# A change to a kernel

A Trainium2 kernel in Tile for eight cores. Each change is traced through the code before it is run; then its result is given, and at the end why.

## The inputs

From the reference program:

~~~python
D_MODEL = 1024
BATCH = 1
SEQ = 512
DEPTH = 1
CONV_DIM = 512
CONV_WIDTH = 31
GLA_HEADS = 4
GLA_DK = 128
GLA_DV = 256
GLA_LOWRANK = 16
GLA_TAU = 16.0
GLA_CHUNK = 64
QK_DIM = GLA_HEADS * GLA_DK
V_DIM = GLA_HEADS * GLA_DV
N_BRANCH = 2
N_GROUPS = 4
EXPERTS_PER_GROUP = 8
N_EXPERTS = N_GROUPS * EXPERTS_PER_GROUP
TOP_K = 2
D_EXPERT = 512
EPS = 1e-6
N_MOD = 6
IN_SIZES = (2 * CONV_DIM, QK_DIM, QK_DIM, V_DIM, V_DIM, GLA_LOWRANK, N_BRANCH * D_MODEL)
IN_DIM = 2 * CONV_DIM + 2 * QK_DIM + 2 * V_DIM + GLA_LOWRANK + N_BRANCH * D_MODEL
kernel_name = "hybrid_conv_gla_hmoe_adaln_block"
_drawn_inputs = setup_float32
def setup_float32(seed: int = 0) -> dict:
    key = jax.random.key(0)
    ks = jax.random.split(key, 32)
    f32 = jnp.float32
    L, D = DEPTH, D_MODEL
    def nrm(k, shape, scale):
        return jax.random.normal(k, shape, f32) * scale
    def gain(k, shape):
        return 1.0 + 0.05 * jax.random.normal(k, shape, f32)
    return {
        "x": jax.random.normal(ks[0], (BATCH, SEQ, D), f32),
        "c": jax.random.normal(ks[1], (BATCH, D), f32),
        "w_ada": nrm(ks[2], (L, D, N_MOD * D), 0.5 * D ** -0.5),
        "b_ada": nrm(ks[3], (L, N_MOD * D), 0.02),
        "g_norm1": gain(ks[4], (L, D)),
        "w_in": nrm(ks[5], (L, D, IN_DIM), D ** -0.5),
        "w_dw": nrm(ks[6], (L, CONV_WIDTH, 1, CONV_DIM), CONV_WIDTH ** -0.5),
        "b_dw": nrm(ks[7], (L, CONV_DIM), 0.02),
        "g_conv_ln": gain(ks[8], (L, CONV_DIM)),
        "b_conv_ln": nrm(ks[9], (L, CONV_DIM), 0.02),
        "w_conv_pw": nrm(ks[10], (L, CONV_DIM, D), CONV_DIM ** -0.5),
        "b_conv_pw": nrm(ks[11], (L, D), 0.02),
        "w_a2": nrm(ks[12], (L, GLA_LOWRANK, QK_DIM), GLA_LOWRANK ** -0.5),
        "b_a2": nrm(ks[13], (L, QK_DIM), 0.02),
        "g_gla_norm": gain(ks[14], (L, V_DIM)),
        "w_gla_o": nrm(ks[15], (L, V_DIM, D), V_DIM ** -0.5),
        "w_out": nrm(ks[16], (L, D, D), D ** -0.5),
        "g_norm2": gain(ks[17], (L, D)),
        "w_router_g": nrm(ks[18], (L, D, N_GROUPS), D ** -0.5),
        "b_router_g": nrm(ks[19], (L, N_GROUPS), 0.01),
        "w_router_e": nrm(ks[20], (L, D, N_EXPERTS), D ** -0.5),
        "b_router_e": nrm(ks[21], (L, N_EXPERTS), 0.01),
        "w1": nrm(ks[22], (L, N_EXPERTS, D, D_EXPERT), D ** -0.5),
        "w3": nrm(ks[23], (L, N_EXPERTS, D, D_EXPERT), D ** -0.5),
        "w2": nrm(ks[24], (L, N_EXPERTS, D_EXPERT, D), D_EXPERT ** -0.5),
        "w_ada_f": nrm(ks[25], (D, 2 * D), 0.5 * D ** -0.5),
        "b_ada_f": nrm(ks[26], (2 * D,), 0.02),
        "g_final": gain(ks[27], (D,)),
    }
def setup_float32(seed=0):
    import zlib
    import numpy as np
    out = dict(_drawn_inputs(seed))
    spreads = {}
    factors = {'b_ada': 3.148,
     'g_norm1': 4.174,
     'b_dw': 8.0,
     'g_conv_ln': 6.823,
     'b_conv_ln': 23.778,
     'b_conv_pw': 23.677,
     'b_a2': 8.0,
     'g_gla_norm': 7.477,
     'g_norm2': 3.353,
     'b_router_g': 8.0,
     'b_router_e': 31.064}
    for name, (base, spread) in spreads.items():
        noise = np.random.default_rng([zlib.crc32(name.encode()), seed]).standard_normal(out[name].shape)
        drawn = base * np.exp(spread * noise) if base else spread * noise
        out[name] = __import__('jax').numpy.asarray(drawn.astype(out[name].dtype))
    for name, factor in factors.items():
        out[name] = (out[name] * factor).astype(out[name].dtype)
    return out
def setup_inputs():
    return {k: jnp.asarray(v).astype(jnp.bfloat16) for k, v in setup_float32(0).items()}
~~~

## The kernel

This version passes the check below.

~~~python
import numpy as np
import concourse.bass as bass
import concourse.tile as tile
from concourse import mybir
F32, F16, BF = mybir.dt.float32, mybir.dt.float16, mybir.dt.bfloat16
AF = mybir.ActivationFunctionType
OP = mybir.AluOpType
G8 = [list(range(8))]
ALL = ("core_a", "core_b", "hbm")
D, S, CAP = 1024, 512, 64
EPS = 1e-6
def input_shard_spec():
    return {
        "c": (None, ALL),
        "w_ada": (None, ALL, None),
        "w_ada_f": (ALL, None),
        "w_dw": (None, None, None, ALL),
        "b_dw": (None, ALL),
        "g_conv_ln": (None, ALL),
        "b_conv_ln": (None, ALL),
        "w_conv_pw": (None, None, ALL),
        "b_conv_pw": (None, ALL),
        "w_a2": (None, None, ("core_a", "core_b")),
        "b_a2": (None, ("core_a", "core_b")),
        "g_gla_norm": (None, ALL),
        "w_gla_o": (None, None, ALL),
        "w1": (None, ALL, None, None),
        "w3": (None, ALL, None, None),
        "w2": (None, ALL, None, None),
    }
def _pack(cols, dt):
    off, parts, o = {}, [], 0
    for k, v in cols.items():
        off[k] = (o, v.shape[1])
        o += v.shape[1]
        parts.append(v)
    return np.concatenate(parts, 1).astype(dt), off
def _consts():
    i = np.arange(128)
    r, c = i[:, None], i[None, :]
    sel = np.zeros((128, 4))
    sel[np.arange(32), np.arange(32) % 4] = 1
    selv = np.zeros((128, 12))
    for p in range(96):
        j, g = p % 12 // 3, p % 3
        selv[p, 4 * g + j] = 1
    sst = np.zeros((128, 2))
    sst[np.arange(16), np.arange(16) % 2] = 1
    a = {
        "ident": np.eye(128),
        "triu": (r <= c) * (-1 / 16.0),
        "rev": (r > c) * (-1 / 16.0),
        "mask": (r <= c) * 1.0,
        "ones": np.ones((128, 128)),
        "mean": np.full((128, 32), 1.0 / 512),
        "sel": sel,
        "selv": selv,
        "sst": sst,
        "dident": (r % 64 == np.arange(64)[None, :]) * 1.0,
        "pos": np.tile((np.arange(64)[:, None] < np.arange(64)[None, :]) * 1.0, (2, 2)),
        "iota": np.tile(np.arange(1, CAP + 1)[None, :], (128, 1)),
    }
    b = {
        "pair": (r % 64 == c % 64) * 1.0,
        "e16": (r == 16) * 1.0,
        "eps": np.full((128, 1), EPS),
    }
    return _pack(a, np.float16), _pack(b, np.float32)
class Pin:
    def __init__(self, eng, tc):
        self._e, self._tc = eng, tc
    def __getattr__(self, n):
        f = getattr(self._e, n)
        def g(*a, **k):
            r = f(*a, **k)
            if hasattr(r, "ins"):
                self._tc.keep_in_program_order(r)
            return r
        return g
def kernel(tc: tile.TileContext, ins: dict, outs: list) -> None:
    nc = tc.nc
    V, A, T, P, SP = (Pin(e, tc) for e in (nc.vector, nc.scalar, nc.tensor, nc.gpsimd, nc.sync))
    out = outs[0]
    (cA_, oA), (cB_, oB) = _consts()
    cAd = nc.inline_tensor(cA_, name="cAd")
    cBd = nc.inline_tensor(cB_, name="cBd")
    pid = nc.sync.partition_id()
    head = pid // 2
    oth = head * 4 + 1 - pid
    with (
        tc.sbuf_pool(name="sb", bufs=1) as sb,
        tc.psum_pool(name="ps", bufs=1) as pp,
        nc.allow_non_contiguous_dma(reason="small vectors and column slices"),
        nc.allow_low_precision(reason="fp16 operands"),
    ):
        def t(shape, dt, name, tag=None, bufs=1):
            return sb.tile(shape, dt, name=name, tag=tag or name, bufs=bufs)
        def tmp(name, p=128, dt=F32):
            return sb.tile([p, 512], dt, name=name, tag="tmp", bufs=8)
        def ps(shape, dt=F32, name="p"):
            return pp.tile(shape, dt, name=name, tag="ps", bufs=8)
        loads = []
        def ld(out_, in_, window=4):
            r_ = SP.dma_start(out=out_, in_=in_)
            if window and len(loads) >= window:
                tc.add_manual_dep(r_.ins, loads[-window].ins.name, mybir.DependencyInfo(mybir.DependencyClass.Sync, mybir.DependencyReason.DATA), reason="paced")
            loads.append(r_)
            return r_
        modr = t([32, 512], F16, "modr")
        modr2 = t([96, 512], F16, "modr2")
        lnr = t([16, 512], F16, "lnr")
        oga = t([128, 8, 512], F16, "oga")
        ogr = oga[:]
        yr = [oga[:, 4 * i:4 * i + 4].rearrange("p a (b f) -> p (a b) f", b=2).bitcast(BF) for i in range(2)]
        zall = t([128, 8, 512], F16, "zall")
        u2r = zall[:]
        fr = [zall[:, 4 * i:4 * i + 4].rearrange("p a (b f) -> p (a b) f", b=2).bitcast(BF) for i in range(2)]
        mTr = t([128, 8, 64], F16, "mTr")
        cbr = t([128, 8, 4], F32, "cbr")
        shared = [modr, modr2, lnr, oga, zall, mTr, cbr]
        cA = t(list(cA_.shape), F16, "cA")
        cB = t(list(cB_.shape), F32, "cB")
        kA = {k: cA[:, o:o + n] for k, (o, n) in oA.items()}
        kB = {k: cB[:, o:o + n] for k, (o, n) in oB.items()}
        ident, ones = kA["ident"], kA["ones"]
        x_sb = t([128, 4, 1024], BF, "x_sb", tag="w1_2")
        csb = t([128, 1], BF, "csb")
        wa1 = t([128, 2048], BF, "wa1", tag="w3_3")
        b16 = t([20, 512], BF, "b16")
        vt = t([32, 128], BF, "vt")
        wa1p = t([128, 8, 32], BF, "wa1p")
        wa2f = t([128, 128], BF, "wa2f")
        V.memset(vt[:], 0.0)
        V.memset(wa1p[:], 0.0)
        V.memset(wa2f[:], 0.0)
        zp = t([128, 544], F16, "zp")
        V.memset(zp[:, 0:32], 0.0)
        A.dma_start(out=csb[:], in_=ins["c"].rearrange("o (p f) -> (o p) f", p=128))
        A.dma_start(out=wa1[:], in_=ins["w_ada"][0, :, 0:2048])
        A.dma_start(out=cA[:], in_=cAd[:])
        A.dma_start(out=cB[:], in_=cBd[:])
        for i in range(4):
            ld(x_sb[:, i], ins["x"][0, 128 * i:128 * i + 128, :], 0)
        w_in = ins["w_in"]
        def win(c0, n):
            return w_in[0, :, bass.ds(c0, n)].rearrange("(k p) f -> p k f", p=128)
        wqk = t([128, 8, 256], BF, "wqk", tag="w2_1")
        wv = t([128, 8, 256], BF, "wv", tag="w3_1")
        wcr = t([128, 2, 8, 128], BF, "wcr")
        wcg, wr_ = wcr[:, 0], wcr[:, 1]
        wgt = t([128, 8, 256], BF, "wgt", tag="w1_3")
        ld(wa1p[:, :, 0:16], win(4096, 16), 0)
        ld(wqk[:, :, 0:128], win(head * 128 + 1024, 128), 0)
        ld(vt[0:8, :], ins["g_norm1"].rearrange("o (k p) -> (o k) p", p=128), 0)
        ld(b16[0:12, :], ins["b_ada"].rearrange("o (k f) -> (o k) f", f=512), 0)
        for j in range(4):
            P.dma_start(out=wa2f[32 * j:32 * j + 16, :], in_=ins["w_a2"][0])
        P.dma_start(out=wa2f[16:17, :], in_=ins["b_a2"][:, :])
        P.dma_start(out=vt[8:9, :], in_=ins["g_gla_norm"][:, :])
        P.dma_start(out=vt[9:10, :], in_=ins["b_conv_pw"][:, :])
        ld(wqk[:, :, 128:256], win(head * 128 + 1536, 128))
        ld(wcg[:, :, 0:64], win(pid * 64, 64))
        ld(wcg[:, :, 64:128], win(pid * 64 + 512, 64))
        ld(wv[:, :, 0:128], win(pid * 128 + 2048, 128))
        ld(wv[:, :, 128:256], win(oth * 128 + 2048, 128))
        ld(wr_, win(pid * 128 + 3072, 128))
        cc_cm = tc.collective(replica_groups=G8, shared_outs=[x_[:] for x_ in shared], sems=14)
        cc = cc_cm.__enter__()
        sems = iter(cc.sems)
        def gather(dst, src, pat):
            s = next(sems)
            inc = cc.remote_dma_broadcast_einops(dst, src, remote_sem=s, repeat=pat)
            cc.wait_inc(s, inc, acquire=[dst])
        def a2a(dst, src, pat):
            s = next(sems)
            inc = cc.remote_dma_broadcast_einops(dst, src, remote_sem=s, rearrange=pat)
            cc.wait_inc(s, inc, acquire=[dst])
        P.dma_start(out=vt[10:11, 0:64], in_=ins["b_dw"][:, :])
        P.dma_start(out=vt[11:12, 0:64], in_=ins["g_conv_ln"][:, :])
        P.dma_start(out=vt[12:13, 0:64], in_=ins["b_conv_ln"][:, :])
        P.dma_start(out=vt[16:32, 0:64], in_=ins["w_dw"][0, 0:31:2, 0, :])
        P.dma_start(out=vt[17:32, 64:128], in_=ins["w_dw"][0, 1:31:2, 0, :])
        dm = t([1, 8], F32, "dm")
        def table(func):
            A.activation(out=dm[0:1, 0:1], in_=kB["eps"][0:1, :], func=func)
        th = t([128, 1], F32, "cth")
        A.activation(out=th[:], in_=csb[:], func=AF.Tanh, scale=0.5)
        ch = t([128, 1], F32, "chalf")
        V.tensor_scalar(out=ch[:], in0=csb[:], scalar1=0.5, scalar2=None, op0=OP.mult)
        ca = t([128, 1], F32, "ca")
        V.scalar_tensor_tensor(out=ca[:], in0=th[:], scalar=1.0, in1=ch[:], op0=OP.add, op1=OP.mult)
        ca32 = t([128, 32], F16, "ca32")
        V.tensor_copy(out=ca32[:], in_=ca[:].to_broadcast([128, 32]))
        ARS = AF.Abs_reciprocal_sqrt
        def mod_partial(wt, dst):
            pm = ps([128, 512], name="pm")
            for j in range(4):
                T.matmul(pm[32 * j:32 * j + 32, :], lhsT=ca32[:], rhs=wt[:, 512 * j:512 * j + 512], start=True, stop=True, tile_position=(0, 32 * j))
            A.copy(out=dst, in_=pm[:])
        xn = t([128, 4, 1024], F16, "xn", tag="w2_0")
        ssx = t([128, 4], F32, "ssx")
        rsx = t([128, 4], F32, "rsx")
        junk = t([128, 1024], F16, "junk")
        junk2 = t([128, 1024], F16, "junk2")
        sq_a = lambda i: A.activation(out=junk[:], in_=x_sb[:, i], func=AF.Square, accum_out=ssx[:, i:i + 1])
        sq_v = lambda i: V.scalar_tensor_tensor(out=junk2[:], in0=x_sb[:, i], scalar=1.0, in1=x_sb[:, i], op0=OP.mult, op1=OP.mult, accum_out=ssx[:, i:i + 1])
        nrm = lambda a, b: A.activation(out=rsx[:, a:b], in_=ssx[:, a:b], func=ARS, scale=1.0 / D, bias=kB["eps"])
        sq_a(0)
        sq_v(1)
        msrc = tmp("msrc", dt=F16)
        mod_partial(wa1, msrc[:])
        gather(modr[:], msrc[0:128:32, :], "R p f -> S (R p) f")
        nrm(0, 2)
        sq_a(2)
        sq_v(3)
        nrm(2, 4)
        for i in range(4):
            V.tensor_scalar(out=xn[:, i], in0=x_sb[:, i], scalar1=rsx[:, i:i + 1], scalar2=None, op0=OP.mult)
        pvt = ps([128, 32], name="pvt")
        T.matmul(pvt[:], lhsT=vt[:], rhs=ident[0:32, 0:32], start=True, stop=True)
        vT = t([128, 32], F32, "vT")
        V.tensor_copy(out=vT[:], in_=pvt[:])
        g1s, ggl, bpw, bdw, lng, lnb = vT[:, 0:8], vT[:, 8:9], vT[:, 9:10], vT[0:64, 10:11], vT[0:64, 11:12], vT[0:64, 12:13]
        xT = [ps([128, 2, 512], F16, name=f"pt{kk}") for kk in range(4)]
        for i in range(4):
            for k in range(8):
                T.transpose(xT[k // 2][:, k % 2, 128 * i:128 * i + 128], xn[:, i, 128 * k:128 * k + 128], ident)
        pmod = ps([128, 4, 4], name="pmod")
        for i in range(4):
            T.matmul(pmod[:, i, :], lhsT=modr[:, 128 * i:128 * i + 128], rhs=kA["sel"][0:32, :], start=True, stop=False)
            T.matmul(pmod[:, i, :], lhsT=b16[0:4, 128 * i:128 * i + 128], rhs=ident[0:4, 0:4], start=False, stop=True)
        A1 = t([128, 8], F32, "A1")
        sh1 = t([128, 8], F32, "sh1")
        pv = pmod.rearrange("p i j -> p j i")
        V.scalar_tensor_tensor(out=A1[:].rearrange("p (j i) -> p j i", j=2), in0=pv[:, 2:4, :], scalar=1.0, in1=g1s.rearrange("p (j i) -> p j i", j=2), op0=OP.add, op1=OP.mult)
        V.tensor_copy(out=sh1[:].rearrange("p (j i) -> p j i", j=2), in_=pv[:, 0:2, :])
        uT = t([128, 8, 512], F16, "uT")
        for k in range(8):
            src = xT[k // 2][:, k % 2, :]
            if k in (1, 4, 6):
                A.activation(out=uT[:, k], in_=src, func=AF.Identity, scale=A1[:, k:k + 1], bias=sh1[:, k:k + 1])
            else:
                V.tensor_scalar(out=uT[:, k], in0=src, scalar1=A1[:, k:k + 1], scalar2=sh1[:, k:k + 1], op0=OP.mult, op1=OP.add)
        ld(wgt[:, :, 0:128], win(pid * 128 + 4112, 128))
        ld(wgt[:, :, 128:256], win(pid * 128 + 5136, 128))
        wpw = t([64, 8, 128], BF, "wpw")
        wgo = t([128, 8, 128], BF, "wgo")
        xo = t([128, 512], BF, "xo")
        wr = t([128, 8, 36], BF, "wr")
        brr = t([1, 36], BF, "brr")
        wa2x = t([128, 4096], BF, "wa2x", tag="w2_3")
        waf = t([128, 2048], BF, "waf", tag="w3_2")
        wo = [t([128, 4, 1024], BF, f"wo{i}", tag=["w2_2", "w3_3"][i]) for i in range(2)]
        w1t = [t([128, 8, 512], BF, f"w1_{e}") for e in range(2)]
        w3t = [t([128, 8, 512], BF, "w3_0"), None]
        w2t = [None] * 4
        def ld1(tile_, w, e):
            src = ins[w][0, e].rearrange("(k p) f -> p k f", p=128)
            n = src.shape[1] // 4
            for j in range(4):
                ld(tile_[:, n * j:n * j + n], src[:, n * j:n * j + n])
        for j in range(4):
            ld(wa2x[:, 1024 * j:1024 * j + 1024], ins["w_ada"][0, :, 2048 + 1024 * j:3072 + 1024 * j])
        for j in range(2):
            ld(waf[:, 1024 * j:1024 * j + 1024], ins["w_ada_f"][:, 1024 * j:1024 * j + 1024])
        ld(b16[12:16, :], ins["b_ada_f"].rearrange("(k f) -> k f", f=512))
        ld(b16[16:18, :], ins["g_norm2"].rearrange("o (k f) -> (o k) f", f=512))
        ld(b16[18:20, :], ins["g_final"].rearrange("(k f) -> k f", f=512))
        ld(wpw[:], ins["w_conv_pw"][0].rearrange("(r p) f -> p r f", p=64))
        ld(wgo[:], ins["w_gla_o"][0].rearrange("(r p) f -> p r f", p=128))
        for i in range(2):
            for j in range(2):
                ld(wo[i][:, 2 * j:2 * j + 2], ins["w_out"][0, 512 * i + 256 * j:512 * i + 256 * j + 256, :].rearrange("(k p) f -> p k f", p=128))
        for hf in range(2):
            ld(xo[64 * hf:64 * hf + 64, :], ins["x"][0, bass.ds(pid * 64, 64), 512 * hf:512 * hf + 512])
        ld(wr[:, :, 0:4], ins["w_router_g"][0].rearrange("(k p) f -> p k f", p=128))
        ld(wr[:, :, 4:36], ins["w_router_e"][0].rearrange("(k p) f -> p k f", p=128))
        ld(brr[:, 0:4], ins["b_router_g"][:, :])
        ld(brr[:, 4:36], ins["b_router_e"][:, :])
        ld1(w1t[0], "w1", 0)
        ld1(w3t[0], "w3", 0)
        ld1(w1t[1], "w1", 1)
        w3t[1] = t([128, 8, 512], BF, "w3_1b", tag="w3_1")
        ld1(w3t[1], "w3", 1)
        w2t[0] = t([128, 4, 1024], BF, "w2_0b", tag="w2_0")
        ld1(w2t[0], "w2", 0)
        w2t[1] = t([128, 4, 1024], BF, "w2_1b", tag="w2_1")
        ld1(w2t[1], "w2", 1)
        w1t.append(t([128, 8, 512], BF, "w1_2b", tag="w1_2"))
        ld1(w1t[2], "w1", 2)
        w3t.append(t([128, 8, 512], BF, "w3_2b", tag="w3_2"))
        ld1(w3t[2], "w3", 2)
        w1t.append(t([128, 8, 512], BF, "w1_3b", tag="w1_3"))
        ld1(w1t[3], "w1", 3)
        w3t.append(t([128, 8, 512], BF, "w3_3b", tag="w3_3"))
        ld1(w3t[3], "w3", 3)
        w2t[2] = t([128, 4, 1024], BF, "w2_2b", tag="w2_2")
        ld1(w2t[2], "w2", 2)
        w2t[3] = t([128, 4, 1024], BF, "w2_3b", tag="w2_3")
        ld1(w2t[3], "w2", 3)
        def projT(w, c0, name):
            p_ = ps([128, 512], name=name)
            for k in range(8):
                T.matmul(p_[:], lhsT=w[:, k, c0:c0 + 128], rhs=uT[:, k], start=(k == 0), stop=(k == 7))
            return p_
        pa = ps([128, 512], name="pa1")
        for kk in range(2):
            for j in range(4):
                T.matmul(pa[32 * j:32 * j + 32, :], lhsT=wa1p[:, 2 * j + kk, :], rhs=uT[:, 2 * j + kk], start=(kk == 0), stop=(kk == 1), tile_position=(0, 32 * j))
        a1 = t([128, 512], F16, "a1")
        A.activation(out=a1[:], in_=pa[:], func=AF.Identity, bias=kB["e16"])
        table(AF.Softplus)
        pq = projT(wqk, 0, "pq")
        pg = ps([128, 4, 128], name="pg")
        for i in range(4):
            T.matmul(pg[:, i], lhsT=a1[:, 128 * i:128 * i + 128], rhs=wa2f[:], start=True, stop=True)
        ls = t([128, 4, 128], F16, "ls")
        A.activation(out=ls[:], in_=pg[:], func=AF.Softplus, scale=-1.0)
        table(AF.Exp)
        pk = projT(wqk, 128, "pk")
        pb = ps([128, 4, 128], name="pb")
        for i in range(4):
            T.matmul(pb[:, i], lhsT=ls[:, i], rhs=kA["triu"], start=True, stop=True)
        prv = ps([128, 3, 128], name="prv")
        for i in range(3):
            T.matmul(prv[:, i], lhsT=kA["rev"], rhs=ls[:, i], start=True, stop=True)
        bc = tmp("bc")[:].rearrange("p (c i) -> p c i", c=4)
        e1 = tmp("e1")[:].rearrange("p (c i) -> p c i", c=4)
        e2 = tmp("e2")[:].rearrange("p (c i) -> p c i", c=4)
        qe = t([128, 4, 128], F32, "qe")
        ke = t([128, 4, 128], F32, "ke")
        pq3, pk3 = pq.rearrange("p (c i) -> p c i", c=4), pk.rearrange("p (c i) -> p c i", c=4)
        em = t([128, 2, 4], F32, "em")
        bsm = t([128, 4, 1], F32, "bsm")
        V.tensor_copy(out=bsm[:], in_=pb[:, :, 63:64])
        for c2 in (slice(0, 2), slice(2, 4)):
            V.tensor_tensor(out=bc[:, c2], in0=pb[:, c2], in1=bsm[:, c2].to_broadcast([128, 2, 128]), op=OP.subtract)
            V.tensor_scalar(out=bc[:, c2], in0=bc[:, c2], scalar1=40.0, scalar2=-40.0, op0=OP.min, op1=OP.max)
        A.activation(out=em[:, 0].unsqueeze(2), in_=bsm[:], func=AF.Exp)
        A.activation(out=em[:, 1].unsqueeze(2), in_=pb[:, :, 127:128], func=AF.Exp)
        el = tmp("el")[:, 0:384].rearrange("p (c i) -> p c i", c=3)
        A.activation(out=el, in_=prv[:], func=AF.Exp)
        for c2 in (slice(0, 2), slice(2, 4)):
            A.activation(out=e1[:, c2], in_=bc[:, c2], func=AF.Exp)
            A.activation(out=e2[:, c2], in_=bc[:, c2], func=AF.Exp, scale=-1.0)
        pkt = ps([128, 3, 128], name="pkt")
        for i in range(3):
            for k in range(8):
                T.matmul(pkt[:, i], lhsT=uT[:, k, 128 * i:128 * i + 128], rhs=wqk[:, k, 128:256], start=(k == 0), stop=(k == 7))
        klt = t([128, 3, 128], F16, "klt")
        V.tensor_tensor(out=klt[:], in0=pkt[:], in1=el, op=OP.mult)
        for c2 in (slice(0, 2), slice(2, 4)):
            V.scalar_tensor_tensor(out=qe[:, c2], in0=pq3[:, c2], scalar=128 ** -0.5, in1=e1[:, c2], op0=OP.mult, op1=OP.mult)
            V.tensor_tensor(out=ke[:, c2], in0=pk3[:, c2], in1=e2[:, c2], op=OP.mult)
        pc = projT(wcg, 0, "pc")
        sg = tmp("sg", 64)
        A.activation(out=sg[:], in_=pc[64:128, :], func=AF.Tanh, scale=0.5)
        v = t([128, 4, 256], F16, "v")
        for i2 in range(2):
            pvv = ps([128, 2, 256], name="pvv")
            for i in range(2):
                for k in range(8):
                    T.matmul(pvv[:, i], lhsT=uT[:, k, 256 * i2 + 128 * i:256 * i2 + 128 * i + 128], rhs=wv[:, k, :], start=(k == 0), stop=(k == 7))
            A.copy(out=v[:, 2 * i2:2 * i2 + 2], in_=pvv[:])
        V.scalar_tensor_tensor(out=zp[0:64, 30:542], in0=sg[:], scalar=1.0, in1=pc[0:64, :], op0=OP.add, op1=OP.mult)
        P.tensor_copy(out=zp[64:128, 31:543], in_=zp[0:64, 30:542])
        dg = t([128, 16, 64], F16, "dg")
        P.tensor_tensor(out=dg[:], in0=kA["dident"].unsqueeze(1).to_broadcast([128, 16, 64]), in1=vT[:, 16:32].unsqueeze(2).to_broadcast([128, 16, 64]), op=OP.mult)
        idb = t([128, 128], BF, "idb")
        P.tensor_copy(out=idb[:], in_=ident)
        iotaM = t([128, CAP, 32], F16, "iotaM")
        P.tensor_copy(out=iotaM[:], in_=kA["iota"].unsqueeze(2).to_broadcast([128, CAP, 32]))
        pat = ps([128, 4, 128], name="pat")
        for i in range(4):
            T.matmul(pat[:, i], lhsT=ke[:, i], rhs=qe[:, i], start=True, stop=True)
        aT = t([128, 4, 128], F16, "aT")
        V.tensor_tensor(out=aT[:], in0=pat[:], in1=kA["mask"].unsqueeze(1).to_broadcast([128, 4, 128]), op=OP.mult)
        pu = ps([128, 2, 256], name="pu")
        pu2 = ps([128, 256], name="pu2")
        for i in range(3):
            T.matmul(pu[:, i] if i < 2 else pu2[:], lhsT=klt[:, i], rhs=v[:, i], start=True, stop=True)
        Ss = tmp("Ss")[:].rearrange("p (c i) -> p c i", c=2)
        Ts = [tmp(f"Ts{i}")[:, 0:256] for i in range(3)]
        emm, eml = em[:, 0, :], em[:, 1, :]
        A.activation(out=Ts[0], in_=pu[:, 0], func=AF.Copy, scale=emm[:, 1:2])
        u0 = tmp("u0")[:, 0:256]
        V.tensor_copy(out=u0, in_=pu[:, 0])
        V.scalar_tensor_tensor(out=Ss[:, 0], in0=u0, scalar=eml[:, 1:2], in1=pu[:, 1], op0=OP.mult, op1=OP.add)
        A.activation(out=Ts[1], in_=Ss[:, 0], func=AF.Copy, scale=emm[:, 2:3])
        V.scalar_tensor_tensor(out=Ss[:, 1], in0=Ss[:, 0], scalar=eml[:, 2:3], in1=pu2[:], op0=OP.mult, op1=OP.add)
        A.activation(out=Ts[2], in_=Ss[:, 1], func=AF.Copy, scale=emm[:, 3:4])
        pr = projT(wr_, 0, "pr")
        ths = tmp("ths")
        A.activation(out=ths[:], in_=pr[:], func=AF.Tanh, scale=0.5)
        sr = tmp("sr")
        V.scalar_tensor_tensor(out=sr[:], in0=ths[:], scalar=1.0, in1=pr[:], op0=OP.add, op1=OP.mult)
        po = [ps([128, 4, 128], name=f"po{h_}") for h_ in range(2)]
        for h_ in range(2):
            hs_ = slice(128 * h_, 128 * h_ + 128)
            for i in range(4):
                T.matmul(po[h_][:, i], lhsT=v[:, i, hs_], rhs=aT[:, i], start=True, stop=(i == 0))
                if i > 0:
                    T.matmul(po[h_][:, i], lhsT=Ts[i - 1][:, hs_], rhs=qe[:, i], start=False, stop=True)
        gh = t([128, 1], F32, "gh")
        V.tensor_scalar(out=gh[:], in0=ggl, scalar1=0.5, scalar2=None, op0=OP.mult)
        ogf = tmp("ogf")
        V.tensor_tensor(out=ogf[:], in0=po[0].rearrange("p c i -> p (c i)"), in1=sr[:], op=OP.mult)
        o2 = t([128, 2, 512], BF, "o2", tag="junk")
        for h_ in range(2):
            A.activation(out=o2[:, h_], in_=po[h_].rearrange("p c i -> p (c i)"), func=AF.Square)
        table(ARS)
        pss = ps([128, 512], name="pss")
        pz = ps([64, 512], name="pz")
        for m in range(16):
            T.matmul(pz[:], lhsT=dg[:, m, :], rhs=zp[:, 2 * m:2 * m + 512], start=(m == 0), stop=(m == 15))
        for h_ in range(2):
            T.matmul(pss[:], lhsT=ones, rhs=o2[:, h_], start=(h_ == 0), stop=(h_ == 1))
        rsb = tmp("rsb")
        A.activation(out=rsb[:], in_=pss[:], func=ARS, scale=1.0 / 256, bias=kB["eps"])
        og = t([128, 512], F16, "og")
        V.scalar_tensor_tensor(out=og[:], in0=ogf[:], scalar=gh[:], in1=rsb[:], op0=OP.mult, op1=OP.mult)
        gather(ogr, og[:], "R p f -> S p R f")
        zc = t([64, 512], F16, "zc")
        A.activation(out=zc[:], in_=pz[:], func=AF.Identity, scale=0.5, bias=bdw)
        zq = t([64, 512], BF, "zq")
        A.activation(out=zq[:], in_=zc[:], func=AF.Square)
        pl = ps([64, 512], name="pl")
        T.matmul(pl[0:32, :], lhsT=kA["mean"][0:64, :], rhs=zc[:], start=True, stop=True, tile_position=(0, 0))
        T.matmul(pl[32:64, :], lhsT=kA["mean"][0:64, :], rhs=zq[:], start=True, stop=True, tile_position=(0, 32))
        lns = t([64, 512], F16, "lns")
        V.tensor_copy(out=lns[:], in_=pl[:])
        gather(lnr[:], lns[0:64:32, :], "R p f -> S (R p) f")
        gts = []
        for b in range(2):
            pgt = projT(wgt, 128 * b, "pgt")
            gts.append(pgt)
        plm = ps([64, 512], name="plm")
        plv = ps([64, 512], name="plv")
        T.matmul(plm[:], lhsT=kA["sst"][0:16, 0:1].to_broadcast([16, 64]), rhs=lnr[:], start=True, stop=True)
        T.matmul(plv[:], lhsT=kA["sst"][0:16, 1:2].to_broadcast([16, 64]), rhs=lnr[:], start=True, stop=True)
        mu = tmp("mu", 64, F16)
        mq = tmp("mq", 64)
        rl = tmp("rl", 64, F16)
        A.copy(out=mu[:], in_=plm[:])
        A.activation(out=mq[:], in_=plm[:], func=AF.Square)
        V.tensor_tensor(out=mq[:], in0=plv[:], in1=mq[:], op=OP.subtract)
        V.tensor_scalar(out=mq[:], in0=mq[:], scalar1=0.0, scalar2=None, op0=OP.max)
        A.activation(out=rl[:], in_=mq[:], func=ARS, bias=kB["eps"][0:64])
        table(AF.Tanh)
        lgh = t([64, 2], F32, "lgh")
        V.tensor_scalar(out=lgh[:], in0=vT[0:64, 11:13], scalar1=0.5, scalar2=None, op0=OP.mult)
        zn = tmp("zn", 64, F16)
        V.tensor_tensor(out=zn[:], in0=zc[:], in1=mu[:], op=OP.subtract)
        V.tensor_tensor(out=zn[:], in0=zn[:], in1=rl[:], op=OP.mult)
        V.tensor_scalar(out=zn[:], in0=zn[:], scalar1=lgh[:, 0:1], scalar2=lgh[:, 1:2], op0=OP.mult, op1=OP.add)
        tz = tmp("tz", 64, F16)
        A.activation(out=tz[:], in_=zn[:], func=AF.Tanh)
        zz = t([64, 512], F16, "zz")
        V.scalar_tensor_tensor(out=zz[:], in0=tz[:], scalar=1.0, in1=zn[:], op0=OP.add, op1=OP.mult)
        gather(zall[0:64], zz[:], "R p f -> S p R f")
        gt = []
        for b in range(2):
            tg = tmp(f"tg{b}")
            A.activation(out=tg[:], in_=gts[b][:], func=AF.Tanh, scale=0.5)
            g_ = t([128, 512], F16, f"gt{b}")
            V.tensor_scalar(out=g_[:], in0=tg[:], scalar1=0.5, scalar2=0.5, op0=OP.mult, op1=OP.add)
            gt.append(g_)
        msr = t([128, 3, 512], F16, "msr", tag="ye")
        for g in range(3):
            mod_partial(wa2x[:, 2048 * g:2048 * g + 2048] if g < 2 else waf, msr[:, g])
        gather(modr2[:], msr[0:128:32], "R p g f -> S (R p g) f")
        pyg = ps([128, 512], name="pyg")
        for r in range(8):
            T.matmul(pyg[:], lhsT=wgo[:, r, :], rhs=ogr[:, r], start=(r == 0), stop=(r == 7))
        mm2 = tmp("mm2")
        V.tensor_tensor(out=mm2[:], in0=pyg[:], in1=gt[1][:], op=OP.mult)
        pyc = ps([128, 512], name="pyc")
        for r in range(8):
            T.matmul(pyc[:], lhsT=wpw[:, r, :], rhs=zall[0:64, r], start=(r == 0), stop=(r == 7))
        mm1 = tmp("mm1")
        V.scalar_tensor_tensor(out=mm1[:], in0=pyc[:], scalar=bpw, in1=gt[0][:], op0=OP.add, op1=OP.mult)
        mT = t([128, 512], F16, "mT")
        V.tensor_tensor(out=mT[:], in0=mm1[:], in1=mm2[:], op=OP.add)
        a2a(mTr[:], mT[:].rearrange("p (s f) -> p s f", s=8), "R p S f -> S p R f")
        vecs = {}
        for vi, n in enumerate(["ga1", "sh2", "sc2", "ga2", "shf", "scf"]):
            pm = ps([128, 512], name="pvec")
            for hf in range(2):
                q = 2 * vi + hf
                T.matmul(pm[64 * hf:64 * hf + 64, :], lhsT=kA["selv"][0:96, q:q + 1].to_broadcast([96, 64]), rhs=modr2[:], start=True, stop=False, tile_position=(0, 64 * hf))
            for hf in range(2):
                q = 2 * vi + hf
                T.matmul(pm[64 * hf:64 * hf + 64, :], lhsT=ident[0:20, 4 + q:5 + q].to_broadcast([20, 64]), rhs=b16[:], start=False, stop=True, tile_position=(0, 64 * hf))
            vecs[n] = t([128, 512], F32, "v_" + n)
            A.copy(out=vecs[n][:], in_=pm[:])
        for gi, n in enumerate(["sc2", "scf"]):
            pm = ps([128, 512], name="pgn")
            for hf in range(2):
                q = 16 + 2 * gi + hf
                T.matmul(pm[64 * hf:64 * hf + 64, :], lhsT=ident[0:20, q:q + 1].to_broadcast([20, 64]), rhs=b16[:], start=True, stop=True, tile_position=(0, 64 * hf))
            V.scalar_tensor_tensor(out=vecs[n][:], in0=vecs[n][:], scalar=1.0, in1=pm[:], op0=OP.add, op1=OP.mult)
        table(ARS)
        py = ps([128, 512], name="py")
        for k in range(8):
            for hf in range(2):
                T.matmul(py[64 * hf:64 * hf + 64, :], lhsT=mTr[:, k], rhs=wo[k // 4][:, k % 4, 512 * hf:512 * hf + 512], start=(k == 0), stop=(k == 7), tile_position=(0, 64 * hf))
        h = t([128, 512], F32, "h")
        V.tensor_tensor(out=h[:], in0=py[:], in1=vecs["ga1"][:], op=OP.mult)
        V.tensor_tensor(out=h[:], in0=h[:], in1=xo[:], op=OP.add)
        def rms_rows(src, name):
            sq = t([128, 1], F32, "sq" + name)
            A.activation(out=junk2[:, 0:512], in_=src, func=AF.Square, accum_out=sq[:])
            pr_ = ps([128, 1], name="prr")
            T.matmul(pr_[:], lhsT=kB["pair"], rhs=sq[:], start=True, stop=True)
            rs = t([128, 1], F32, "rs" + name)
            A.activation(out=rs[:], in_=pr_[:], func=ARS, scale=1.0 / D, bias=kB["eps"])
            return rs
        hs = t([128, 512], F32, "hs", tag="qe")
        u2 = t([128, 512], F16, "u2")
        rs2 = rms_rows(h[:], "2")
        table(AF.Exp)
        V.tensor_tensor(out=hs[:], in0=h[:], in1=vecs["sc2"][:], op=OP.mult)
        V.scalar_tensor_tensor(out=u2[:], in0=hs[:], scalar=rs2[:], in1=vecs["sh2"][:], op0=OP.mult, op1=OP.add)
        gather(u2r, u2[:], "R p f -> S p R f")
        put = ps([128, 4, 128], F16, name="put")
        for j in range(4):
            T.transpose(put[:, j], u2[:, 128 * j:128 * j + 128], ident)
        u2T = t([128, 4, 128], F16, "u2T")
        V.tensor_copy(out=u2T[:], in_=put[:])
        pl_ = ps([128, 36], name="plg")
        for k in range(8):
            for half in range(2):
                T.matmul(pl_[64 * half:64 * half + 64, :], lhsT=u2T[:, k % 4, 64 * (k // 4):64 * (k // 4) + 64], rhs=wr[:, k, :], start=(k == 0), stop=False, tile_position=(0, 64 * half))
        for half in range(2):
            T.matmul(pl_[64 * half:64 * half + 64, :], lhsT=ones[0:1, 0:64], rhs=brr[:], start=False, stop=True, tile_position=(0, 64 * half))
        lg = t([128, 36], F32, "lg")
        V.tensor_copy(out=lg[:], in_=pl_[:])
        gm = t([128, 8], F32, "gm")
        V.tensor_reduce(out=gm[:, 0:1], in_=lg[:, 0:4], axis=mybir.AxisListType.X, op=OP.max)
        V.tensor_scalar(out=gm[:, 1:2], in0=gm[:, 0:1], scalar1=-1.0, scalar2=None, op0=OP.mult)
        eg = t([128, 4], F32, "eg")
        A.activation(out=eg[:], in_=lg[:, 0:4], func=AF.Exp, bias=gm[:, 1:2], accum_out=gm[:, 2:3])
        bigm = t([128, 4], F32, "bigm")
        V.tensor_scalar(out=bigm[:], in0=lg[:, 0:4], scalar1=gm[:, 0:1], scalar2=-1e30, op0=OP.is_lt, op1=OP.mult)
        lem = t([128, 4, 8], F32, "lem")
        V.tensor_tensor(out=lem[:], in0=lg[:, 4:36].rearrange("p (g e) -> p g e", g=4), in1=bigm[:].unsqueeze(2).to_broadcast([128, 4, 8]), op=OP.add)
        lemf = lem[:].rearrange("p g e -> p (g e)")
        mx = t([128, 8], F32, "mx")
        V.max(out=mx[:], in_=lemf)
        nv = t([128, 1], F32, "nv")
        V.tensor_scalar(out=nv[:], in0=mx[:, 0:1], scalar1=-1.0, scalar2=None, op0=OP.mult)
        ee = t([128, 32], F32, "ee")
        A.activation(out=ee[:], in_=lemf, func=AF.Exp, bias=nv[:])
        e2_ = t([128, 1], F32, "e2_")
        A.activation(out=e2_[:], in_=mx[:, 1:2], func=AF.Exp, bias=nv[:])
        den = t([128, 2], F32, "den")
        V.scalar_tensor_tensor(out=den[:, 0:1], in0=e2_[:], scalar=1.0, in1=gm[:, 2:3], op0=OP.add, op1=OP.mult)
        V.reciprocal(out=den[:, 1:2], in_=den[:, 0:1])
        V.tensor_scalar(out=ee[:], in0=ee[:], scalar1=den[:, 1:2], scalar2=None, op0=OP.mult)
        comb = t([128, 32], F32, "comb")
        V.scalar_tensor_tensor(out=comb[:], in0=lemf, scalar=mx[:, 1:2], in1=ee[:], op0=OP.is_ge, op1=OP.mult)
        a2a(cbr[:], comb[:].rearrange("p (s e) -> p s e", s=8), "R p S e -> S p R e")
        cbf = cbr[:].rearrange("p r e -> p (r e)")
        mk = t([128, 32], F16, "mk")
        V.tensor_scalar(out=mk[:], in0=cbf, scalar1=0.0, scalar2=None, op0=OP.is_gt)
        ppos = ps([128, 32], name="ppos")
        T.matmul(ppos[:], lhsT=kA["pos"][0:64, :], rhs=mk[0:64, :], start=True, stop=False)
        for r in range(1, 8):
            T.matmul(ppos[:, 4 * r:32], lhsT=ones[0:64, :], rhs=mk[0:64, 0:32 - 4 * r], start=False, stop=(r == 7))
        posm = t([128, 32], F16, "posm")
        V.scalar_tensor_tensor(out=posm[:], in0=ppos[:], scalar=1.0, in1=mk[:], op0=OP.add, op1=OP.mult)
        Pm = t([128, CAP, 32], F16, "Pm", tag="uT")
        V.tensor_tensor(out=Pm[:], in0=iotaM[:], in1=posm[:].unsqueeze(1).to_broadcast([128, CAP, 32]), op=OP.is_equal)
        c16r = t([128, 32], F16, "c16r")
        V.tensor_copy(out=c16r[:], in_=cbf)
        Pr = Pm[:].rearrange("p s (r e) -> p r e s", r=8)
        xg = t([128, 8, 256], F16, "xg", tag="wcr")
        for q in range(4):
            px = [ps([128, 256], name=f"px{hf}") for hf in range(2)]
            for r in range(8):
                for hf in range(2):
                    T.matmul(px[hf][:], lhsT=u2r[64 * hf:64 * hf + 64, r, 128 * q:128 * q + 128], rhs=Pr[64 * hf:64 * hf + 64, r], start=(r == 0), stop=(r == 7), tile_position=(64 * hf, 0))
            V.tensor_copy(out=xg[:, q], in_=px[0][:])
            A.copy(out=xg[:, 4 + q], in_=px[1][:])
        hid = t([128, 4, 4, 64], F16, "hid", tag="v")
        ye = t([128, 2, 1024], BF, "ye")
        wsl = t([128, 2], F32, "wsl")
        PT = t([128, 2, 8, 64], F16, "PT", tag="dg")
        def up(e):
            ph = ps([128, 2, 4, 64], name="ph")
            for a_, wt in ((0, w1t[e]), (1, w3t[e])):
                for f in range(4):
                    for k in range(8):
                        T.matmul(ph[:, a_, f], lhsT=wt[:, k, 128 * f:128 * f + 128], rhs=xg[:, k, 64 * e:64 * e + 64], start=(k == 0), stop=(k == 7))
            tt = tmp("tt")[:, 0:256].rearrange("p (f s) -> p f s", f=4)
            sl = tmp("sl")[:, 0:256].rearrange("p (f s) -> p f s", f=4)
            A.activation(out=tt, in_=ph[:, 0], func=AF.Tanh, scale=0.5)
            V.scalar_tensor_tensor(out=sl, in0=tt, scalar=1.0, in1=ph[:, 0], op0=OP.add, op1=OP.mult)
            V.scalar_tensor_tensor(out=hid[:, e], in0=sl, scalar=0.5, in1=ph[:, 1], op0=OP.mult, op1=OP.mult)
        def down(q):
            for hf in range(2):
                pe_ = ps([128, 512], name="pye")
                for f in range(4):
                    for j in range(2):
                        e = 2 * q + j
                        T.matmul(pe_[64 * j:64 * j + 64, :], lhsT=hid[:, e, f], rhs=w2t[e][:, f, 512 * hf:512 * hf + 512], start=(f == 0), stop=(f == 3), tile_position=(0, 64 * j))
                A.activation(out=ye[:, q, 512 * hf:512 * hf + 512], in_=pe_[:], func=AF.Copy, scale=wsl[:, q:q + 1])
        up(0)
        ppt = ps([128, 2, 8, 64], F16, name="ppt")
        for q in range(2):
            for r in range(8):
                for j in range(2):
                    T.transpose(ppt[64 * j:64 * j + 64, q, r], Pr[0:64, r, 2 * q + j], ident[0:64, 0:64], tile_position=(0, 64 * j))
        A.copy(out=PT[:], in_=ppt[:])
        pws = ps([128, 2], name="pws")
        for q in range(2):
            for r in range(8):
                for j in range(2):
                    e = 2 * q + j
                    T.matmul(pws[64 * j:64 * j + 64, q:q + 1], lhsT=Pr[0:64, r, e], rhs=c16r[0:64, 4 * r + e:4 * r + e + 1], start=(r == 0), stop=(r == 7), tile_position=(0, 64 * j))
        V.tensor_copy(out=wsl[:], in_=pws[:])
        up(1)
        up(2)
        down(0)
        up(3)
        down(1)
        table(ARS)
        h2 = t([128, 512], F32, "h2", tag="ke")
        ypt = t([128, 2, 8, 256], BF, "ypt", tag="w1_0")
        for c2 in range(2):
            yp = ypt[:, c2]
            for s2 in range(4):
                py_ = ps([128, 2, 256], name="pys")
                for s in range(2):
                    for q in range(2):
                        for hf in range(2):
                            c0 = 512 * hf + 256 * c2
                            T.matmul(py_[64 * hf:64 * hf + 64, s], lhsT=PT[:, q, 2 * s2 + s], rhs=ye[:, q, c0:c0 + 256], start=(q == 0), stop=(q == 1), tile_position=(0, 64 * hf))
                if s2 % 2 == 0:
                    V.tensor_copy(out=yp[:, 2 * s2:2 * s2 + 2], in_=py_[:])
                else:
                    A.copy(out=yp[:, 2 * s2:2 * s2 + 2], in_=py_[:])
            a2a(yr[c2], yp, "R p S f -> S p R f")
        sqf = t([128, 2], F32, "sqf")
        for c2 in range(2):
            cs = slice(256 * c2, 256 * c2 + 256)
            pyt = ps([128, 256], name="pyt")
            for r in range(8):
                T.matmul(pyt[:], lhsT=idb[:], rhs=yr[c2][:, r], start=(r == 0), stop=(r == 7))
            V.tensor_tensor(out=h2[:, cs], in0=pyt[:], in1=vecs["ga2"][:, cs], op=OP.mult)
            V.tensor_tensor(out=h2[:, cs], in0=h2[:, cs], in1=h[:, cs], op=OP.add)
            A.activation(out=junk2[:, cs], in_=h2[:, cs], func=AF.Square, accum_out=sqf[:, c2:c2 + 1])
        prf = ps([128, 1], name="prf")
        for c2 in range(2):
            T.matmul(prf[:], lhsT=kB["pair"], rhs=sqf[:, c2:c2 + 1], start=(c2 == 0), stop=(c2 == 1))
        rsf = t([128, 1], F32, "rsf")
        A.activation(out=rsf[:], in_=prf[:], func=ARS, scale=1.0 / D, bias=kB["eps"])
        V.tensor_tensor(out=h2[:], in0=h2[:], in1=vecs["scf"][:], op=OP.mult)
        for c2 in range(2):
            cs = slice(256 * c2, 256 * c2 + 256)
            fin = t([128, 256], BF, "fin", bufs=2)
            V.scalar_tensor_tensor(out=fin[:], in0=h2[:, cs], scalar=rsf[:], in1=vecs["shf"][:, cs], op0=OP.mult, op1=OP.add)
            gather(fr[c2], fin[:], "R p f -> S p R f")
            for hf in range(2):
                eng = (SP, A)[hf]
                eng.dma_start(out=out[0].rearrange("(r p) f -> p r f", p=64)[:, :, 512 * hf + 256 * c2:512 * hf + 256 * c2 + 256], in_=fr[c2][64 * hf:64 * hf + 64])
        cc_cm.__exit__(None, None, None)
~~~

## The check

Each version is built for the chip and then run in the instruction-level simulator with its race detector on. The run must end, and the outputs must be finite and agree with the reference within bounds. A version can fail by a data race, a semaphore race, a deadlock, NaN or inf, wrong values, a read of memory that it has not written, or a refusal by the build. The simulator fills memory that was never written with NaN and refuses most reads of bytes that still belong to an earlier tile. Tile gives a tile its slot at its first write; tiles of one tag take their slots in the order in which the code first writes them, while other ready work may be reordered; a deadlock over slots is found when the kernel is built.

## Change 1, to the kernel above

~~~diff
--- before.py
+++ after.py
@@ -62,6 +62,7 @@
     }
     b = {
         "pair": (r % 64 == c % 64) * 1.0,
+        "sel": sel,
         "e16": (r == 16) * 1.0,
         "eps": np.full((128, 1), EPS),
     }
@@ -106,8 +107,8 @@
                 tc.add_manual_dep(r_.ins, loads[-window].ins.name, mybir.DependencyInfo(mybir.DependencyClass.Sync, mybir.DependencyReason.DATA), reason="paced")
             loads.append(r_)
             return r_
-        modr = t([32, 512], F16, "modr")
-        modr2 = t([96, 512], F16, "modr2")
+        modr = t([32, 512], F32, "modr")
+        modr2 = t([96, 512], F32, "modr2")
         lnr = t([16, 512], F16, "lnr")
         oga = t([128, 8, 512], F16, "oga")
         ogr = oga[:]
@@ -207,7 +208,7 @@
         nrm = lambda a, b: A.activation(out=rsx[:, a:b], in_=ssx[:, a:b], func=ARS, scale=1.0 / D, bias=kB["eps"])
         sq_a(0)
         sq_v(1)
-        msrc = tmp("msrc", dt=F16)
+        msrc = tmp("msrc")
         mod_partial(wa1, msrc[:])
         gather(modr[:], msrc[0:128:32, :], "R p f -> S (R p) f")
         nrm(0, 2)
@@ -227,7 +228,7 @@
                 T.transpose(xT[k // 2][:, k % 2, 128 * i:128 * i + 128], xn[:, i, 128 * k:128 * k + 128], ident)
         pmod = ps([128, 4, 4], name="pmod")
         for i in range(4):
-            T.matmul(pmod[:, i, :], lhsT=modr[:, 128 * i:128 * i + 128], rhs=kA["sel"][0:32, :], start=True, stop=False)
+            T.matmul(pmod[:, i, :], lhsT=modr[:, 128 * i:128 * i + 128], rhs=kB["sel"][0:32, :], start=True, stop=False)
             T.matmul(pmod[:, i, :], lhsT=b16[0:4, 128 * i:128 * i + 128], rhs=ident[0:4, 0:4], start=False, stop=True)
         A1 = t([128, 8], F32, "A1")
         sh1 = t([128, 8], F32, "sh1")
@@ -250,7 +251,7 @@
         brr = t([1, 36], BF, "brr")
         wa2x = t([128, 4096], BF, "wa2x", tag="w2_3")
         waf = t([128, 2048], BF, "waf", tag="w3_2")
-        wo = [t([128, 4, 1024], BF, f"wo{i}", tag=["w2_2", "w3_3"][i]) for i in range(2)]
+        wo = [t([128, 4, 1024], BF, f"wo{i}", tag=["w2_2", "w3_2"][i]) for i in range(2)]
         w1t = [t([128, 8, 512], BF, f"w1_{e}") for e in range(2)]
         w3t = [t([128, 8, 512], BF, "w3_0"), None]
         w2t = [None] * 4
@@ -368,7 +369,7 @@
         P.tensor_tensor(out=dg[:], in0=kA["dident"].unsqueeze(1).to_broadcast([128, 16, 64]), in1=vT[:, 16:32].unsqueeze(2).to_broadcast([128, 16, 64]), op=OP.mult)
         idb = t([128, 128], BF, "idb")
         P.tensor_copy(out=idb[:], in_=ident)
-        iotaM = t([128, CAP, 32], F16, "iotaM")
+        iotaM = t([128, CAP, 32], F16, "iotaM", tag="w3_3")
         P.tensor_copy(out=iotaM[:], in_=kA["iota"].unsqueeze(2).to_broadcast([128, CAP, 32]))
         pat = ps([128, 4, 128], name="pat")
         for i in range(4):
@@ -465,7 +466,7 @@
             g_ = t([128, 512], F16, f"gt{b}")
             V.tensor_scalar(out=g_[:], in0=tg[:], scalar1=0.5, scalar2=0.5, op0=OP.mult, op1=OP.add)
             gt.append(g_)
-        msr = t([128, 3, 512], F16, "msr", tag="ye")
+        msr = t([128, 3, 512], F32, "msr", tag="w2_2")
         for g in range(3):
             mod_partial(wa2x[:, 2048 * g:2048 * g + 2048] if g < 2 else waf, msr[:, g])
         gather(modr2[:], msr[0:128:32], "R p g f -> S (R p g) f")
@@ -483,11 +484,18 @@
         V.tensor_tensor(out=mT[:], in0=mm1[:], in1=mm2[:], op=OP.add)
         a2a(mTr[:], mT[:].rearrange("p (s f) -> p s f", s=8), "R p S f -> S p R f")
         vecs = {}
+        mhi = t([96, 512], F16, "mhi", tag="a1")
+        mlo = t([96, 512], F16, "mlo", tag="ls")
+        V.tensor_copy(out=mhi[:], in_=modr2[:])
+        V.tensor_tensor(out=mlo[:], in0=modr2[:], in1=mhi[:], op=OP.subtract)
         for vi, n in enumerate(["ga1", "sh2", "sc2", "ga2", "shf", "scf"]):
             pm = ps([128, 512], name="pvec")
             for hf in range(2):
                 q = 2 * vi + hf
-                T.matmul(pm[64 * hf:64 * hf + 64, :], lhsT=kA["selv"][0:96, q:q + 1].to_broadcast([96, 64]), rhs=modr2[:], start=True, stop=False, tile_position=(0, 64 * hf))
+                T.matmul(pm[64 * hf:64 * hf + 64, :], lhsT=kA["selv"][0:96, q:q + 1].to_broadcast([96, 64]), rhs=mhi[:], start=True, stop=False, tile_position=(0, 64 * hf))
+            for hf in range(2):
+                q = 2 * vi + hf
+                T.matmul(pm[64 * hf:64 * hf + 64, :], lhsT=kA["selv"][0:96, q:q + 1].to_broadcast([96, 64]), rhs=mlo[:], start=False, stop=False, tile_position=(0, 64 * hf))
             for hf in range(2):
                 q = 2 * vi + hf
                 T.matmul(pm[64 * hf:64 * hf + 64, :], lhsT=ident[0:20, 4 + q:5 + q].to_broadcast([20, 64]), rhs=b16[:], start=False, stop=True, tile_position=(0, 64 * hf))
~~~

### Trace

1. The diff in order, without judgement.
 - `_consts`: adds `"sel": sel` to the fp32 pack, so `cB` grows by 4 columns, 16 B per partition.
 - `modr`, `modr2`: F16 to F32, 1024 B to 2048 B per partition each; both are shared collective outputs.
 - `msrc`: F32 in tag `tmp` (slot size 2048 B).
 - `pmod` matmul: rhs becomes `kB["sel"]`, F32, against F32 `modr`.
 - `wo[1]`: tag moves from `w3_3` to `w3_2`.
 - `iotaM`: own tag becomes `w3_3`; 64·32·2 = 4096 B.
 - `msr`: F32, 3·512·4 = 6144 B, tag moves from `ye` to `w2_2`.
 - New `mhi` (tag `a1`) and `mlo` (tag `ls`), two V instructions, and a third pair of matmuls per `pvec` bank.

2. Does the new `sel` operand reach its reader correctly? `_pack` lays out `pair` at 0, `sel` at 128, `e16` at 132, `eps` at 260; `kB` is built from the same offsets. `cB` is filled by `A.dma_start(out=cB[:], in_=cBd[:])`. The matmul has lhsT `modr[:, 128*i:...]` [32,128] F32 and rhs [32,4] F32, the same dtype pairing as `T.matmul(pr_[:], lhsT=kB["pair"], rhs=sq[:]...)`. The next matmul of each group is BF16 by F16 into the same fp32 PSUM columns. That group opens with start and closes with stop as before. Operands are sound.

3. Does the exchange keep matching shapes? Source `msrc[0:128:32, :]` is [4,512] F32, destination [32,512] F32 under `"R p f -> S (R p) f"`: 8·4 = 32 rows. For `modr2`: `msr[0:128:32]` is [4,3,512], 8·4·3 = 96 rows. Dtypes agree on both sides and the count of `next(sems)` calls is unchanged. `msrc` is 2048 B, equal to the other F32 `tmp` tiles, so that slot does not grow.

4. Space: `modr` and `modr2` add 2048 B, `cB` 16 B, while `iotaM` gives up its own 4096 B. Tag `ye` stays at `ye`'s 2·1024·2 = 4096 B. `msr`'s 6144 B and `iotaM`'s 4096 B fit under the 8192 B slots of `w2_2` and `w3_3`. The sum falls.

5. The split `mhi`/`mlo`: V writes `mhi` from `modr2` after its gather, then `mlo = modr2 - mhi`, two SBUF inputs both starting at partition 0. Tag `a1`: the old `a1` is last read by the `pg` matmuls, long before. Tag `ls`: last read by `pb`, `prv`, also earlier. Each slot is 1024 B and each new tile needs 1024 B. Per `pvec` bank half, start=True comes on `mhi`, then `mlo` and `b16` accumulate. The halves cover partitions 0-63 and 64-127, separate quadrants, so one half's start does not clear the other's bits. Numerically this is sound.

6. Tag `w3_2`, one slot: the code writes `waf`, then `wo[1]`, then `w3_2b`. `waf` is read by `mod_partial(... else waf, ...)` at g=2. `wo[1]`'s load on SP must therefore stall until that matmul has run, and SP is pinned, so `xo`, `wr`, `brr` and the expert loads stall behind it. Does that g=2 matmul need any of those? Its inputs are `ca32` and `waf`; earlier T work uses `wgt`, `wgo`, `wpw`, all loaded or used from loads issued before `wo[1]`. Taken alone, this order can make progress once g=2 runs.

7. Tag `w2_2`, one slot (bufs=1). Code order of first writes: `wo[0]` in the load block, `w2_2b` by `ld1(w2t[2], "w2", 2)` in the same load block, then `msr` by `A.copy(out=dst, in_=pm[:])` inside `mod_partial`, much further down. So `msr` is third on the slot.
 Who releases the first? `wo[0]` is read by `py`, `rhs=wo[k // 4][...]` for k=0..3. T is pinned, and `py` stands after the `pvec` matmuls. The first of those reads `mhi`, which V copies from `modr2`, which is filled by `gather(modr2[:], msr[0:128:32], ...)`, which needs `msr`.
 Who releases the second? `w2_2b` is read in `down(1)` with e=2, later still, and downstream of `hid`, `xg`, `u2r`, `h`, and so of `vecs["ga1"]`.

8. Following it: `msr` needs the slot, held by `wo[0]` until `py`; `py` waits on `vecs` matmuls ahead of it and on `mTr`; those matmuls wait on `modr2`; `modr2` waits on `msr`. That is a closed cycle even before counting `w2_2b`. Could `msr` be first written ahead of `wo[0]`? Tiles of one tag are first written in code order, and the `wo[0]` load precedes the `msr` copy by well over a hundred lines, so no schedule reverses it.

9. Tag `w3_3`, one slot. First writes: `wa1` on the A queue, then `w3_3b` by `ld1(w3t[3], "w3", 3)`, then `iotaM` by `P.tensor_copy(out=iotaM[:], ...)`, which stands after the load block. Does `iotaM` finish before `w3_3b` is needed? It is the reverse: `w3_3b` is released by `up(3)`, reading `w3t[3]`. `up(3)` reads `xg`, which comes from `Pr`, a view of `Pm`, computed by `V.tensor_tensor(out=Pm[:], in0=iotaM[:], ...)`. `iotaM` waits on `w3_3b`'s readers, and those readers wait on `iotaM`. A second closed cycle, independent of step 8. Before the change `iotaM` had its own tag, and `w3_3` held `wa1`, `wo[1]`, `w3_3b`, all in load order.

10. Step 6 revisited: its stall also sits in the chain, since A's first `msr` copy (g=0) is blocked by step 8. With one `w2_2` slot, the copies for g=0..2 wait, yet the three `pm` banks come from 8 `ps` slots, so g=2's matmul could still run. That detail changes nothing about the two cycles.

11. Weighing: no illegal operand, shape mismatch or space overflow was found, and the numbers would be finite and closer to fp32. Two slot cycles are certain on every schedule, because they rest on code order in single-slot tags. No data moves before they bind, so no race or wrong value can be met earlier. Slot cycles are found at build time. The forecast is a deadlock, over `w2_2` (`wo[0]`/`w2_2b` against `msr`) or `w3_3` (`w3_3b` against `iotaM`), whichever is reported.

Verdict before the run: it deadlocks (chance of passing: 3 in 100).

### Result

The version deadlocked.

~~~text
concourse.bass_interp.DeadlockException: Deadlock detected!
Tile w3_2b_322 (needed by I-323, InstDMACopy from kernel.py::76) is waiting for a slot of tag 'w3_2' of pool 'sb' (bufs=1); all of that tag's slots are held by wo1_265.
If the tiles on a line above must be live at the same time, raise bufs= for their tag or give some of them another tag.
Core 0, ins I-324, InstDMACopy from kernel.py::76 deadlocked waiting for instruction I-323, InstDMACopy from kernel.py::76 to start in instruction I-324
Core 0, ins I-325, InstDMACopy from kernel.py::76 deadlocked waiting for instruction I-324, InstDMACopy from kernel.py::76 to start in instruction I-325
Core 0, ins I-331, InstDMACopy from kernel.py::76 deadlocked waiting for instruction I-326, InstDMACopy from kernels/tile_own_455054d2e1c
~~~

## Trying a fix

Step 8 found it: `py`, blocked there through `msr`, also reads `wo1_265`, so `w3_2b_322` (I-323) cannot take `w3_2`; I-324 and I-325 queue behind; the I-331 line is cut. `msr` needs slot `uT`, between `uT` and `Pm`; step 9's `iotaM` needs `ye`, before `ye`.

~~~diff
--- before.py
+++ after.py
@@ -370,5 +370,5 @@
         idb = t([128, 128], BF, "idb")
         P.tensor_copy(out=idb[:], in_=ident)
-        iotaM = t([128, CAP, 32], F16, "iotaM", tag="w3_3")
+        iotaM = t([128, CAP, 32], F16, "iotaM", tag="ye")
         P.tensor_copy(out=iotaM[:], in_=kA["iota"].unsqueeze(2).to_broadcast([128, CAP, 32]))
         pat = ps([128, 4, 128], name="pat")
@@ -467,5 +467,5 @@
             V.tensor_scalar(out=g_[:], in0=tg[:], scalar1=0.5, scalar2=0.5, op0=OP.mult, op1=OP.add)
             gt.append(g_)
-        msr = t([128, 3, 512], F32, "msr", tag="w2_2")
+        msr = t([128, 3, 512], F32, "msr", tag="uT")
         for g in range(3):
             mod_partial(wa2x[:, 2048 * g:2048 * g + 2048] if g < 2 else waf, msr[:, g])
~~~

The last readers of `uT` are the `pgt` matmuls, ahead of `msr`; `Pm` comes after the exchange. `iotaM` is last read for `Pm`, before `down` writes `ye`. The 6144 B fit in 8192 B and the 4096 B match `ye`, so no slot grows. `wo[1]` stays in `w3_2`: its load waits for the `waf` matmul, which needs no later load. A hidden race or numeric fault remains a small risk. Chance of passing: 90 in 100.

The patched version passed the check.

The pass confirms that the build stop is gone and that `wo[1]` can stay in `w3_2`. The two moves were not tested alone, and the patched version was not run on a chip. The patch cures the fault for the check and keeps the change's fp32 exchange and its `mhi`/`mlo` split. It gives up little freedom of order: the copies into `msr` already followed the `pgt` matmuls, since the matmuls they read stand after those on the pinned `T`. What is new is that `Pm` also waits for the sends of `msr` to release the slot.

## Why change 1 failed

The rule comes from the check's text: a slot is given at first write, in code order within a tag. A tile in a single-slot tag must therefore not be needed, directly or through other work, by any reader of a tile written there earlier.

Before the change, `msr` shared `ye` only with the later `ye`, and `iotaM` had a tag of its own. `w2_2` and `w3_3` held nothing that a small tile had to wait for.

On a chip. The build stops while the instructions are being ordered, so no program exists and nothing reaches a chip.

The trace in hindsight. Steps 7 and 8 decided it, and they hold.

Step 2 is false in "`eps` at 260": `r` is a single column, so `e16` is one column wide and `eps` is at 133. The operands are sound all the same.

Step 6 is false in "earlier T work uses `wgt`, `wgo`, `wpw`": `pyg` and `pyc`, which read `wgo` and `wpw`, stand after the g=2 `mod_partial`; only `wgt` is earlier. Its conclusion, that the `wo[1]` move alone can make progress, is borne out by the patched version, which keeps that move and passes.

Step 10 is false in "its stall also sits in the chain": `wo1` holds `w3_2`, so that stall had ended. The report bears out that step's claim that the g=2 matmul could still run. Step 11 is false in "over `w2_2` ... or `w3_3` ..., whichever is reported": the report names `w3_2`.

The `w3_3` cycle of step 9 follows from the code but is not named in the printed message; the patched version has neither it nor the `w2_2` one.

To carry over. When a tile is moved into a single-slot tag, list the tag's first writes in code order and check that no reader of an earlier holder depends on the moved tile, and that no reader of the moved tile depends on a later holder. The tag in the deadlock message may be only where the pinned load queue stopped.
